# A change to a kernel

A Trainium2 kernel in Tile for eight cores. Each change is traced through the code before it is run; then its result is given, and at the end why.

## The inputs

From the reference program:

~~~python
D_MODEL = 2048
BATCH = 1
SEQ = 256
DEPTH = 1
H_A = 8
KV_A = 2
HPG_A = H_A // KV_A
HD_A = 128
L_CMP = 32
STRIDE_CMP = 16
L_SEL = 64
N_SEL = 8
WIN_A = 512
H_B = 8
KV_B = 2
HPG_B = H_B // KV_B
HD_B = 64
WIN_B = 128
H_C = 4
HD_C = 128
BLK_C = 256
TOPK_C = 3
Q_BLOCK = 128
GATHER_CHUNK = 64
N_GROUPS = 4
EXP_PER_GROUP = 8
N_EXPERTS = N_GROUPS * EXP_PER_GROUP
D_EXPERT = 256
TOPK_EXPERT = 2
LN_EPS = 1e-5
NEG_INF = -1e30
Q_A_W = H_A * HD_A
KV_A_W = 3 * 2 * KV_A * HD_A
GATE_A_W = 3 * H_A
Q_B_W = H_B * HD_B
KV_B_W = KV_B * HD_B
C_W = H_C * HD_C
MERGE_W = 3 * D_MODEL
IN_WIDTHS = (Q_A_W, KV_A_W, GATE_A_W, Q_B_W, KV_B_W, KV_B_W, C_W, C_W, C_W, MERGE_W)
D_IN = sum(IN_WIDTHS)
kernel_name = 'hybrid_nsa_swa_moba_hmoe'
~~~

The reference program's inputs, by name, type and shape, before any split over the cores:

~~~text
x: bfloat16 [1, 256, 2048]
w_in: bfloat16 [1, 2048, 11032]
nsa_cmp_pos: bfloat16 [1, 2, 32, 128]
nsa_cmp_w: bfloat16 [1, 2, 32, 128, 128]
sink_b: bfloat16 [1, 8]
w_br_a: bfloat16 [1, 1024, 2048]
w_br_b: bfloat16 [1, 512, 2048]
w_br_c: bfloat16 [1, 512, 2048]
w_out: bfloat16 [1, 2048, 2048]
ln1_g: bfloat16 [1, 2048]
ln1_b: bfloat16 [1, 2048]
w_group: bfloat16 [1, 2048, 4]
b_group: bfloat16 [1, 4]
w_router: bfloat16 [1, 2048, 32]
b_router: bfloat16 [1, 32]
w_gate: bfloat16 [1, 32, 2048, 256]
w_up: bfloat16 [1, 32, 2048, 256]
w_down: bfloat16 [1, 32, 256, 2048]
ln2_g: bfloat16 [1, 2048]
ln2_b: bfloat16 [1, 2048]
~~~

## The kernel

This version passes the check below. Parts that the changes do not touch are left out, as marked.

~~~python
import contextlib
import numpy as np
import ml_dtypes
from concourse import mybir
import concourse.bass as bass
BF = mybir.dt.bfloat16
F32 = mybir.dt.float32
ACT = mybir.ActivationFunctionType
ALU = mybir.AluOpType
AX = mybir.AxisListType
ds = bass.ds
CORES = ("core_a", "core_b", "hbm")
G8 = [list(range(8))]
ALPHA = 2.0 ** 0.25
EPS = 1e-5
NEG = -1e30
CAP = 64
WBUFS = 12
INF = 4
ENGS = [mybir.EngineType.PE, mybir.EngineType.Activation, mybir.EngineType.DVE, mybir.EngineType.Pool, mybir.EngineType.SP]
def input_shard_spec():
    return {
        "w_br_a": (None, None, CORES),
        "w_br_b": (None, None, CORES),
        "w_br_c": (None, None, CORES),
        "w_out": (None, CORES, None),
        "w_gate": (None, CORES, None, None),
        "w_up": (None, CORES, None, None),
        "w_down": (None, CORES, None, None),
    }
def _const_table():
    i = np.arange(128)
    r, c = i[:, None], i[None, :]
    return np.concatenate([np.eye(128), (r < c % 32) & (r < 32), (r % 32 == c % 32) / 2048.0, r == c // 32], 1).astype(np.float32).astype(ml_dtypes.bfloat16)
def _index_table():
    out = np.zeros((8, 16), np.int32)
    out[:, 0] = [1536, 1792, 2048, 2304, 1024, 1280, 768, 3096]
    out[:, 1] = [2584, 2968, 0, 384, 3352, 3736, 4120, 4504]
    out[:, 2] = [2 + 16, 2 + 16, 2 + 16, 3 + 16, 3 + 16, 3 + 16, 12, 13]
    for pid in range(8):
        for r in range(8):
            m3 = 3 if pid in (2, 3) else 0
            out[pid, 3 + r] = ((pid + r // 2) & (3 - m3)) + (m3 & (r % 3))
    return out
def _scale_table():
# ... lines 46 to 59 left out
def kernel(tc, ins, outs):
    nc = tc.nc
    SYNC = mybir.DependencyInfo(mybir.DependencyClass.Sync, mybir.DependencyReason.DATA)
    cb_d = nc.inline_tensor(_const_table(), name="const_bf_tab")
    tab_d = nc.inline_tensor(_index_table(), name="index_tab")
    sc_d = nc.inline_tensor(_scale_table(), name="scale_tab")
    with contextlib.ExitStack() as es:
        wp = es.enter_context(tc.sbuf_pool(name="wp", bufs=WBUFS))
        one = es.enter_context(tc.sbuf_pool(name="one", bufs=1))
        psp = es.enter_context(tc.psum_pool(name="psp", bufs=8))
        def bank(name, shape, dt=F32):
            return psp.tile(shape, dt, name=name, tag="bank")
        def wtile(name, shape):
            return wp.tile(shape, BF, name=name, tag="w")
# ... lines 74 to 76 left out
        def wload(out, in_, inflight=3):
            if tiny:
                tload(*tiny.pop(0))
            d = nc.sync.dma_start(out=out, in_=in_)
            if len(stream) >= inflight:
                tc.add_manual_dep(d.ins, stream[-inflight].ins.name, SYNC, reason="pace")
            if hold:
                tc.add_manual_dep(d.ins, hold.pop(), SYNC, reason="exchange first")
            stream.append(d)
            return d
        def sload(out, in_):
            nc.scalar.dma_start(out=out, in_=in_)
        def tload(out, in_):
            nc.sync.dma_start(out=out, in_=in_)
        xn = one.tile([128, 2, 2048], BF, name="xn", tag="N")
        xv = ins["x"][0].rearrange("(c p) d -> p c d", p=128)
        cb = one.tile([128, 384], BF, name="cb")
        sload(cb[:, 0:128], cb_d[:, 0:128])
        for c in range(2):
            for hb in range(2):
                sload(xn[:, c, hb * 1024:hb * 1024 + 1024], xv[:, c, hb * 1024:hb * 1024 + 1024])
        idb, tri, blkb = [cb[:, i * 128:i * 128 + 128] for i in range(3)]
        ones = one.tile([128, 128], BF, name="ones")
        nc.gpsimd.memset(ones[:], 0.0)
        nc.gpsimd.memset(ones[0:32], 1.0)
        iot = one.tile([128, CAP, 4], BF, name="iot")
        nc.gpsimd.iota(iot[:], pattern=[[1, CAP], [0, 4]], base=0, channel_multiplier=0, allow_small_or_imprecise_dtypes=True)
        key = one.tile([128, 256], F32, name="key", tag="s3")
        nc.gpsimd.iota(key[:], pattern=[[1, 256]], base=0, channel_multiplier=0, allow_small_or_imprecise_dtypes=True)
        kce = one.tile([128, 15], F32, name="kce")
        nc.gpsimd.iota(kce[:], pattern=[[16, 15]], base=31, channel_multiplier=0, allow_small_or_imprecise_dtypes=True)
        sc = one.tile([128, 12], F32, name="sc")
        class Regs:
            def __init__(self, eng):
                self.pid = eng.partition_id()
                self.made = {}
            def __getattr__(self, k):
                if k not in self.made:
                    sa, pid = nc.s_assert_within, self.pid
                    self.made[k] = {
                        "grp": lambda: sa(pid >> 2, 0, 1),
                        "hlf": lambda: sa(pid >> 1, 0, 3),
                        "par": lambda: sa(pid & 1, 0, 1),
                        "six": lambda: sa((self.hlf + 1) >> 2, 0, 1),
                        "two": lambda: sa((self.hlf + 3) >> 2, 0, 1),
                        "mid": lambda: sa((self.hlf & 1) - self.six, 0, 1),
                        "four": lambda: sa(pid & 3, 0, 3),
                        "third": lambda: sa((pid * 11) >> 5, 0, 2),
                    }[k]()
                return self.made[k]
        def late_sc():
            nc.scalar.dma_start(out=sc[:], in_=sc_d[ds(Regs(nc.scalar).pid, 1), :, :].rearrange("a p f -> p (a f)"))
        rok = sc[:, 5:6]
        def table(eng, pid_, col, lo, hi):
            return eng.value_load(tab_d[ds(pid_, 1), col:col + 1], min_val=lo, max_val=hi)
        rs = Regs(nc.sync)
        pid = rs.pid
        col_a = table(nc.sync, pid, 0, 0, 3096)
        col_b = table(nc.sync, pid, 1, 0, 4504)
        wv = ins["w_in"][0].rearrange("(k p) c -> p k c", p=128)
        wia = wtile("wia", [128, 16, 256])
        for q in range(4):
            wload(wia[:, 4 * q:4 * q + 4], wv[:, 4 * q:4 * q + 4, ds(col_a, 256)], 5)
        lnr = one.tile([4, 4, 512], BF, name="lnr", tag="s7")
        for i, nm in enumerate(("ln1_g", "ln1_b", "ln2_g", "ln2_b")):
            tiny.append((lnr[:, i], ins[nm][0].rearrange("(q f) -> q f", q=4)))
        sel4 = one.tile([4, 128], BF, name="sel4")
        tiny.append((sel4[:], cb_d[0:4, 384:512]))
        snk = one.tile([128, 8], BF, name="snk")
        tiny.append((snk[:], ins["sink_b"][0:1, :].partition_broadcast(128)))
        wib = []
        for q in range(2):
            t = wtile(f"wib{q}", [128, 8, 384])
            for hf in range(2):
                kk = 8 * q + 4 * hf
                wload(t[:, 4 * hf:4 * hf + 4], wv[:, kk:kk + 4, ds(col_b, 384)], INF)
            wib.append(t)
        cw = one.tile([128, 2, 4, 128], BF, name="cw", tag="s4")
        for kv in range(2):
            wload(cw[:, kv], ins["nsa_cmp_w"][0, kv].rearrange("l d e -> d l e")[:, ds(pid * 4, 4), :], INF)
        cp8 = one.tile([8, 128], BF, name="cp8")
        for kv in range(2):
            tiny.append((cp8[kv * 4:kv * 4 + 4, :], ins["nsa_cmp_pos"][0, kv][ds(pid * 4, 4), :]))
        wga = one.tile([128, 16, 24], BF, name="wga")
        wload(wga[:], wv[:, :, 2560:2584], INF)
        def wquarter(t, v, n=16):
            for q in range(0, n, 4):
                wload(t[:, q:q + 4], v[:, q:q + 4], INF)
        wmg = []
        def load_mg(i):
            t = wtile(f"wmg{i}", [128, 16, 256])
            for q in range(0, 16, 4):
                wload(t[:, q:q + 4], wv[:, q:q + 4, ds(4888 + i * 2048 + pid * 256, 256)], INF)
            wmg.append(t)
        load_mg(0)
        rb = one.tile([128, 36], BF, name="rb")
        tiny.append((cb[:, 128:384], cb_d[:, 128:384]))
        tiny.append((rb[:, 0:4], ins["b_group"][0:1, :].partition_broadcast(128)))
        tiny.append((rb[:, 4:36], ins["b_router"][0:1, :].partition_broadcast(128)))
        load_mg(1)
        load_mg(2)
# ... lines 178 to 181 left out
        wbc = one.tile([128, 4, 256], BF, name="wbc")
# ... lines 183 to 187 left out
        cf = one.tile([128, 256], F32, name="cf")
        idf, blk = cf[:, 0:128], cf[:, 128:256]
        wrf = one.tile([128, 8, 2, 32], BF, name="wrf")
        wload(wrf[:], ins["w_router"][0].rearrange("(c p j) e -> p c j e", p=128, j=2), INF)
        wgf = one.tile([128, 8, 2, 4], BF, name="wgf")
        wload(wgf[:], ins["w_group"][0].rearrange("(c p j) e -> p c j e", p=128, j=2), INF)
        wg, wu, wd = [None] * 4, [None] * 4, [None] * 4
        def after(op, n=INF):
            hold.extend([op.ins.name] * n)
        def load_gu(e):
            for nm, lst in (("w_gate", wg), ("w_up", wu)):
                lst[e] = wtile(f"{nm}{e}", [128, 16, 256])
                for q in range(4):
                    pieces.append((lst[e], ins[nm][0, e].rearrange("(k p) c -> p k c", p=128), 4 * q))
        def load_pieces(n):
            for t, v, q in pieces[:n]:
                wload(t[:, q:q + 4], v[:, q:q + 4], INF)
            del pieces[:n]
        pieces = []
        def load_down():
            for e in range(4):
                wd[e] = wtile(f"wdn{e}", [128, 2, 4, 2, 256])
            for h in range(2):
                for e in range(4):
                    v = ins["w_down"][0, e].rearrange("(k p) (q h c) -> p k q h c", p=128, q=4, h=2)
                    for f in range(2):
                        wload(wd[e][:, f, :, h], v[:, f, :, h], INF)
        load_gu(0)
        load_gu(1)
        load_pieces(12)
        late_sc()
        es.enter_context(tc.manual_schedule(engines={mybir.EngineType.PE, mybir.EngineType.Activation,
                                                     mybir.EngineType.DVE, mybir.EngineType.Pool}))
        wrm = one.tile([128, 512], BF, name="wrm", tag="th0")
        nc.vector.memset(wrm[:], 0.0)
        def warm(n, after=None):
            pw_ = bank("pwarm", [128, 512])
            for _ in range(n):
                nc.tensor.matmul(pw_[:], lhsT=wrm[:, 0:128], rhs=wrm[:], start=True, stop=True)
        warm(7)
        rt = Regs(nc.tensor)
        i_qa = table(nc.tensor, rt.pid, 2, 12, 19)
        for k_ in ("grp", "par", "six", "two"):
            getattr(rt, k_)
        xT = one.tile([128, 16, 256], BF, name="xT", tag="X")
        for c in range(2):
            for hb in range(2):
                pt = bank("pxt", [128, 8, 128], BF)
                for j in range(8):
                    k = hb * 8 + j
                    nc.tensor.transpose(pt[:, j, :], xn[:, c, k * 128:(k + 1) * 128], idb)
                dst = xT[:, hb * 8:hb * 8 + 8, c * 128:(c + 1) * 128]
                if hb == 0:
                    nc.vector.tensor_copy(dst, pt[:])
                else:
                    nc.scalar.copy(dst, pt[:])
        bias = one.tile([128, 926], BF, name="bias", tag="s6")
        b_n0, b_n1 = bias[:, 0:128], bias[:, 128:384]
        b_c = [bias[:, 384:399], bias[:, 399:414]]
        b_b1, b_cc = bias[:, 414:670], bias[:, 670:926]
        dist = one.tile([128, 256], F32, name="dist", tag="sg0")
        far = one.tile([128, 256], F32, name="far", tag="sg1")
        def alibi(out, keys, n, t, slope):
            d = dist[:, 0:n]
            nc.vector.tensor_scalar(d, keys, sc[:, t:t + 1], sc[:, slope:slope + 1], op0=ALU.subtract, op1=ALU.mult)
            nc.vector.scalar_tensor_tensor(out, d, NEG, d, op0=ALU.mult, op1=ALU.min)
        def biases():
            alibi(b_n0, key[:, 0:128], 128, 8, 6)
            alibi(b_n1, key[:], 256, 9, 6)
            for i in range(2):
                alibi(b_c[i], kce[:], 15, 8 + i, 6)
            alibi(b_cc, key[:], 256, 10, 7)
            nc.vector.tensor_scalar(far[:], key[:], sc[:, 8:9], NEG, op0=ALU.is_le, op1=ALU.mult)
            nc.vector.tensor_tensor(b_b1, b_n1, far[:], op=ALU.add)
        zs = one.tile([128, 6, 256], BF, name="zs", tag="s5")
        nc.gpsimd.memset(zs[:, 5:6], 0.0)
        zb = one.tile([128, 8, 256], BF, name="zb", tag="zb")
        rv, ra, rp = Regs(nc.vector), Regs(nc.scalar), Regs(nc.gpsimd)
        selx = one.tile([128, 4, 128], BF, name="selx", tag="th1")
        nc.gpsimd.memset(selx[:], 0.0)
        for q in range(4):
            nc.gpsimd.tensor_copy(selx[:, q, 32 * q:32 * q + 32], idb[:, ds(rp.four * 32, 32)])
        om = one.tile([128, 640], BF, name="om")
        nc.gpsimd.memset(om[64:128, 384:640], 0.0)
        onef = one.tile([128, 128], F32, name="onef")
        nc.gpsimd.memset(onef[:], 1.0)
        mhalf = one.tile([128, 1], F32, name="mhalf")
        nc.gpsimd.memset(mhalf[:], -0.5)
        zr = one.tile([128, 24, 256], BF, name="zr", tag="Z")
        zra, zrb = zr[:, 0:16].rearrange("p (r a) t -> p r a t", a=2), zr[:, 16:24]
        cva = one.tile([128, 8, 62], F32, name="cva", tag="s8")
        tg = one.tile([128, 3, 2, 256], BF, name="tg")
        gate_work = [(i, m, q) for i in range(3) for q in range(2) for m in range(2)]
        pgs = {}
        def merge_gates(n):
            for _ in range(n):
                i, m, q = gate_work.pop(0)
                if q == 0:
                    pgs[i, m] = bank("pg", [128, 256])
                for k in range(8 * q, 8 * q + 8):
                    nc.tensor.matmul(pgs[i, m][:], lhsT=wmg[i][:, k, m * 128:(m + 1) * 128], rhs=xT[:, k, :],
                                     start=(k == 0), stop=(k == 15))
                if q == 1:
                    nc.scalar.activation(tg[:, i, m], pgs[i, m][:], ACT.Tanh, scale=0.5)
        def zdyn(b, t0=0, n=256):
            tt = slice(t0, t0 + n) if isinstance(t0, int) else ds(t0, n)
            return zr[:, ds(b, 1), tt].rearrange("p a t -> p (a t)")
        nmx = one.tile([128, 9], F32, name="nmx")
        sm = one.tile([128, 9], F32, name="sm")
        rr = one.tile([128, 9], F32, name="rr")
        widths = [15, 128, 128, 15, 256, 256, 128, 256, 256]
        pb = [one.tile([128, w], BF, name=f"pb{u}") for u, w in enumerate(widths)]
        def pu(u):
            return pb[u][:]
        def logits(ps, b, q, k):
            nc.tensor.matmul(ps, lhsT=idb, rhs=b, start=True, stop=False)
            nc.tensor.matmul(ps, lhsT=q, rhs=k, start=False, stop=True)
        def softmax(u, src):
            nc.scalar.activation(pu(u), src, ACT.Exp, bias=nmx[:, u:u + 1], accum_out=sm[:, u:u + 1])
        def finish(us, gate=None, step=1):
            sl = slice(us[0], us[-1] + 1, step)
            nc.vector.reciprocal(rr[:, sl], sm[:, sl])
            if gate is not None:
                nc.vector.tensor_tensor(rr[:, sl], rr[:, sl], gate, op=ALU.mult)
            for u in us:
                eng = nc.gpsimd if u == 7 else nc.vector
                eng.tensor_scalar(pu(u), pu(u), rr[:, u:u + 1], None, op0=ALU.mult)
        def negmax(sl, src):
            nc.vector.tensor_reduce(nmx[:, sl], src, axis=AX.X, op=ALU.max, negate=True)
        pT = one.tile([128, 11, 128], BF, name="pT", tag="s2")
        tu = [(4, 0), (4, 1), (5, 0), (5, 1), (1, 0), (2, 0), (8, 0), (8, 1), (6, 0), (7, 0), (7, 1)]
        idx = {ub: n for n, ub in enumerate(tu)}
        def transposes(lo, hi, eng):
            pt = bank("ptr", [128, hi - lo, 128], BF)
            for n in range(lo, hi):
                u, kk = tu[n]
                nc.tensor.transpose(pt[:, n - lo, :], pu(u)[:, kk * 128:(kk + 1) * 128], idb)
            eng(pT[:, lo:hi], pt[:])
        with tc.collective(replica_groups=G8, shared_outs=[zr[:], cva[:]], sems=3) as cc:
            pza = [bank(f"pza{j}", [128, 256]) for j in range(2)]
            for k, j in [(k, j) for k in range(12) for j in range(2)] + [(k, j) for j in range(2) for k in range(12, 16)]:
                nc.tensor.matmul(pza[j][:], lhsT=wia[:, k, j * 128:(j + 1) * 128], rhs=xT[:, k, :],
                                 start=(k == 0), stop=(k == 15))
            nc.scalar.mul(zs[:, 0], pza[0][:], sc[:, 0:1])
            nc.vector.tensor_scalar(zs[:, 1], pza[1][:], sc[:, 1:2], None, op0=ALU.mult)
            inc = cc.remote_dma_broadcast_einops(zra, zs[:, 0:2], remote_sem=cc.sems[0], repeat="R p a f -> S p R a f")
            zbsel = []
            zeng = [nc.vector, nc.scalar, nc.gpsimd] * 3
            for r in range(8):
                zbsel.append(table(zeng[r], (rv, ra, rp)[r % 3].pid, 3 + r, 0, 3))
            biases()
            nc.gpsimd.tensor_copy(idf, idb)
            nc.gpsimd.tensor_copy(blk, blkb)
            pzb = [bank(f"pzb{j}", [128, 1, 256]) for j in range(3)]
            for k, j in [(k, j) for k in range(12) for j in range(3)] + [(k, j) for j in range(3) for k in range(12, 16)]:
                nc.tensor.matmul(pzb[j][:, 0, :], lhsT=wib[k // 8][:, k % 8, j * 128:(j + 1) * 128],
                                 rhs=xT[:, k, :], start=(k == 0), stop=(k == 15))
            nc.vector.tensor_scalar(zs[:, 2], pzb[0][:, 0], sc[:, 2:3], None, op0=ALU.mult)
            nc.scalar.mul(zs[:, 3], pzb[1][:, 0], sc[:, 3:4])
            nc.vector.tensor_scalar(zs[:, 4], pzb[2][:, 0], sc[:, 4:5], None, op0=ALU.mult)
            for r in range(8):
                src = zs[:, ds(zbsel[r] + 2, 1), :].rearrange("p a t -> p (a t)")
                (zeng[r].copy if zeng[r] is nc.scalar else zeng[r].tensor_copy)(zb[:, r, :], src)
            inc2 = cc.remote_dma_broadcast_einops(zrb, zb[:], remote_sem=cc.sems[1], rearrange="R p S f -> S p R f")
            lnq = one.tile([128, 4, 512], BF, name="lnq", tag="s8b")
            plns = [bank("pln", [128, 512]) for _ in range(4)]
            for i in range(4):
                nc.tensor.matmul(plns[i][:], lhsT=sel4[:], rhs=lnr[:, i], start=True, stop=True)
            pxo = bank("pxo", [128, 512])
            own = xn[:, ds(rt.grp, 1), :].rearrange("p a c -> p (a c)")
            for q in range(4):
                nc.tensor.matmul(pxo[:], lhsT=selx[:, q], rhs=own[:, q * 512:q * 512 + 512], start=(q == 0), stop=(q == 3))
            pcp = bank("pcp", [128, 8], BF)
            nc.tensor.transpose(pcp[:], cp8[:], idb[0:8, 0:8])
            cpT = one.tile([128, 8], BF, name="cpT")
            nc.scalar.copy(cpT[:], pcp[:])
            cc.wait_inc(cc.sems[0], inc, acquire=[zr[:, 0:16]])
            pcv = bank("pcv", [128, 2, 31])
            for kv in range(2):
                for lq in range(4):
                    nc.tensor.matmul(pcv[:, kv, 0:30], lhsT=cw[:, kv, lq, :],
                                     rhs=zr[:, 8 + 2 * kv:10 + 2 * kv, ds(rt.pid * 4 + lq, 15, step=16)],
                                     start=(lq == 0), stop=(lq == 3))
                for lq in range(4):
                    nc.tensor.matmul(pcv[:, kv, 30:31], lhsT=cw[:, kv, lq, :], rhs=cpT[:, kv * 4 + lq:kv * 4 + lq + 1],
                                     start=(lq == 0), stop=(lq == 3))
            cvs = one.tile([128, 62], F32, name="cvs")
            nc.vector.tensor_copy(cvs[:], pcv[:].rearrange("p a b -> p (a b)"))
            inc3 = cc.remote_dma_broadcast_einops(cva[:], cvs[:], remote_sem=cc.sems[2], repeat="R p f -> S p R f")
            vn = one.tile([128, 4, 2, 128], BF, name="vn", tag="s3")
            pvt = bank("pvt", [128, 2, 2, 128], BF)
            for i, b in ((0, rt.grp + 2), (1, rt.grp + 6)):
                for kk in range(2):
                    nc.tensor.transpose(pvt[:, i, kk, :], zdyn(b, kk * 128, 128), idb)
            nc.scalar.copy(vn[:, 0:2], pvt[:, 0:2])
            pvb = bank("pvb", [128, 2, 64])
            for kk in range(2):
                nc.tensor.matmul(pvb[:, kk, :], lhsT=zr[:, 15, kk * 128:(kk + 1) * 128], rhs=cb[:, ds(rt.grp * 64, 64)], start=True, stop=True)
            nc.scalar.copy(vn[:, 3, :, 0:64], pvb[:])
            pqb = bank("pqb", [64, 256])
            nc.tensor.matmul(pqb[:], lhsT=cb[:, ds(rt.grp * 64, 64)], rhs=zr[:, 14, :], start=True, stop=True)
            kbt = one.tile([64, 256], BF, name="kbt")
            nc.scalar.copy(kbt[:], pqb[:])
            xres = one.tile([128, 2, 256], F32, name="xres", tag="s1")
            nc.scalar.mul(xres[:].rearrange("p h f -> p (h f)"), pxo[:], ALPHA)
            for i in range(4):
                (nc.vector.tensor_copy if i < 3 else nc.scalar.copy)(lnq[:, i], plns[i][:])
            pga = bank("pga", [128, 2, 24])
            for c in range(2):
                for k in range(16):
                    nc.tensor.matmul(pga[:, c, :], lhsT=xT[:, k, c * 128:(c + 1) * 128], rhs=wga[:, k, :],
                                     start=(k == 0), stop=(k == 15))
            ga = one.tile([128, 2, 24], F32, name="ga")
            nc.scalar.activation(ga[:], pga[:], ACT.Tanh, scale=0.5)
            gs = one.tile([128, 2, 3], F32, name="gs")
            nc.vector.tensor_scalar(gs[:], ga[:, :, ds(rv.pid * 3, 3)], 0.5, 0.5, op0=ALU.mult, op1=ALU.add)
            nc.vector.tensor_tensor(gs[:, 0, 0:1], gs[:, 0, 0:1], rok, op=ALU.mult)
            skf = one.tile([128, 2], F32, name="skf")
            nc.vector.tensor_scalar(skf[:, 0:1], snk[:, ds(rv.pid, 1)], 1.0, None, op0=ALU.mult)
            nc.vector.tensor_scalar(skf[:, 1:2], skf[:, 0:1], -1.0, None, op0=ALU.mult)
            pgb = bank("pgb", [128, 2, 4, 128], BF)
            for i in range(2):
                lv = lnq[:, i].rearrange("p (h f j) -> p h j f", h=2, j=2)
                for h in range(2):
                    for j in range(2):
                        nc.tensor.transpose(pgb[:, i, 2 * h + j, :], lv[:, h, j], idb)
            gbf = one.tile([128, 2, 4, 4], F32, name="gbf")
# ... lines 415 to 417 left out
            q0, q1 = zdyn(i_qa, 0, 128), zdyn(i_qa, 128, 128)
            k0, k1 = zdyn(rt.grp), zdyn(rt.grp + 4)
            s1 = bank("s1", [128, 2, 256])
            logits(s1[:, 0, :], b_n1, q1, k0)
            logits(s1[:, 1, :], b_n1, q1, k1)
            negmax(slice(4, 6), s1[:])
            s0 = bank("s0", [128, 2, 128])
            logits(s0[:, 0, :], b_n0, q0, zdyn(rt.grp, 0, 128))
            logits(s0[:, 1, :], b_n0, q0, zdyn(rt.grp + 4, 0, 128))
            pqq = bank("pqq", [64, 256])
            nc.tensor.matmul(pqq[:], lhsT=cb[:, ds(rt.par * 64, 64)], rhs=zdyn(rt.six + 16), start=True, stop=True)
            softmax(4, s1[:, 0, :])
            softmax(5, s1[:, 1, :])
            negmax(slice(1, 3), s0[:])
            softmax(1, s0[:, 0, :])
            softmax(2, s0[:, 1, :])
            qb = one.tile([64, 256], BF, name="qb")
            nc.vector.tensor_copy(qb[:], pqq[:])
            s3 = bank("s3", [128, 256])
            logits(s3[:], b_cc, zdyn(rt.six + 20, nc.s_assert_within(rt.par * 128, 0, 128), 128), zdyn(rt.grp + 21))
            merge_gates(2)
            s2 = bank("s2", [128, 384])
# ... lines 440 to 442 left out
        cvr = one.tile([128, 2, 31], F32, name="cvr")
        nc.vector.tensor_reduce(cvr[:].rearrange("p a b -> p (a b)"), cva[:].rearrange("p r f -> p f r"), axis=AX.X, op=ALU.add)
        kvcT = one.tile([128, 2, 15], BF, name="kvcT")
        for kv in range(2):
            nc.vector.tensor_scalar(kvcT[:, kv, :], cvr[:, kv, ds(rv.grp * 15, 15)], cvr[:, kv, 30:31], None, op0=ALU.add)
        finish((4, 5), gs[:, 1, 1:3])
        s4 = bank("s4", [128, 2, 16])
        logits(s4[:, 0, 0:15], b_c[0], q0, kvcT[:, 0, :])
        logits(s4[:, 1, 0:15], b_c[1], q1, kvcT[:, 0, :])
        negmax(slice(0, 4, 3), s4[:, :, 0:15])
        softmax(0, s4[:, 0, 0:15])
# ... lines 454 to 456 left out
        vcn = one.tile([15, 128], BF, name="vcn")
# ... lines 458 to 468 left out
        pcT = one.tile([15, 2, 128], BF, name="pcT")
# ... lines 470 to 475 left out
        esk = one.tile([128, 2], F32, name="esk")
        nc.scalar.activation(esk[:], nmx[:, 6:8], ACT.Exp, bias=skf[:, 0:1])
        pvt2 = bank("pvt2", [128, 2, 128], BF)
        for kk in range(2):
            nc.tensor.transpose(pvt2[:, kk, :], zdyn(rt.two + 22, kk * 128, 128), idb)
        merge_gates(1)
        po = bank("po", [128, 256])
        for c in range(2):
            mm = []
            for br, u in ((0, 1 + 3 * c), (1, 2 + 3 * c)):
                for kk in range(c + 1):
                    mm.append((vn[:, br, kk, :], pT[:, idx[(u, kk)], :]))
            mm.append((vcn[:], pcT[:, c, :]))
            for n, (l, r) in enumerate(mm):
                nc.tensor.matmul(po[:, c * 128:(c + 1) * 128], lhsT=l, rhs=r, start=(n == 0), stop=(n == len(mm) - 1))
        nc.vector.tensor_copy(om[:, 0:256], po[:])
        nc.vector.tensor_tensor(sm[:, 6:8], sm[:, 6:8], esk[:], op=ALU.add)
        finish((6, 7, 8))
        nc.scalar.copy(vn[:, 2], pvt2[:])
        merge_gates(1)
        transposes(6, 11, nc.vector.tensor_copy)
        oall = one.tile([128, 8, 640], BF, name="oall", tag="R1")
        with tc.collective(replica_groups=G8, shared_outs=[oall[:]], sems=2) as cc:
            inc2 = cc.remote_dma_broadcast_einops(oall[:, :, 0:256], om[:, 0:256], remote_sem=cc.sems[1], repeat="R p f -> S p R f")
            merge_gates(1)
            poc = bank("poc", [128, 128])
            for kk in range(2):
                nc.tensor.matmul(poc[:], lhsT=vn[:, 2, kk, :], rhs=pT[:, idx[(8, kk)], :], start=(kk == 0), stop=(kk == 1))
            nc.vector.tensor_copy(om[:, 256:384], poc[:])
            pob = bank("pob", [64, 256])
            nc.tensor.matmul(pob[:, 0:128], lhsT=vn[:, 3, 0, 0:64], rhs=pT[:, idx[(6, 0)], :], start=True, stop=True)
            for kk in range(2):
                nc.tensor.matmul(pob[:, 128:256], lhsT=vn[:, 3, kk, 0:64], rhs=pT[:, idx[(7, kk)], :], start=(kk == 0), stop=(kk == 1))
            nc.scalar.copy(om[0:64, 384:640], pob[:])
            inc = cc.remote_dma_broadcast_einops(oall[:, :, 256:640], om[:, 256:640], remote_sem=cc.sems[0], repeat="R p f -> S p R f")
            merge_gates(len(gate_work))
            gw = one.tile([128, 16, 36], F32, name="gw")
            cpr = one.tile([128, 2, 36], F32, name="cpr")
            bw = one.tile([128, 16, 36], F32, name="bw", tag="s2")
            cc.wait_inc(cc.sems[1], inc2, acquire=[oall[:, :, 0:256]])
            cc.wait_inc(cc.sems[0], inc, acquire=[oall[:, :, 256:640]])
        mg = one.tile([128, 2, 256], BF, name="mg")
        for m in range(2):
            cs = slice(m * 128, (m + 1) * 128)
            mu = one.tile([128, 3, 256], F32, name=f"mu{m}", tag=("mu", "zb")[m])
            for br in (0, 2, 1):
                pbr = bank("pbr", [128, 256])
                if br == 0:
                    mm = [(wba[:, h, cs], oall[:, h, 0:256]) for h in range(8)]
                elif br == 1:
                    mm = [(wbb[:, h, cs], oall[0:64, h, 384:640]) for h in range(8)]
                else:
                    mm = [(wbc[:, j, cs], oall[:, 2 * j:2 * j + 2, 256:384]) for j in range(4)]
                for n, (l, r) in enumerate(mm):
                    nc.tensor.matmul(pbr[:], lhsT=l, rhs=r, start=(n == 0), stop=(n == len(mm) - 1))
                nc.vector.scalar_tensor_tensor(mu[:, br], tg[:, br, m], 1.0, pbr[:], op0=ALU.add, op1=ALU.mult)
                if br == 2:
                    nc.gpsimd.tensor_tensor(mu[:, 0], mu[:, 0], mu[:, 2], op=ALU.add)
            nc.vector.tensor_tensor(mg[:, m], mu[:, 0], mu[:, 1], op=ALU.add)
        for i, t in ((0, gw), (1, bw)):
            gb_ = gbf[:, i].rearrange("p q a -> p (q a)").unsqueeze(2)
            nc.gpsimd.tensor_tensor(t[:, :, 0:4], wgf[:].rearrange("p c j e -> p (c j) e"), gb_.to_broadcast([128, 16, 4]), op=ALU.mult)
            nc.gpsimd.tensor_tensor(t[:, :, 4:36], wrf[:].rearrange("p c j e -> p (c j) e"), gb_.to_broadcast([128, 16, 32]), op=ALU.mult)
        def partial_half(nm, ysrc, h, lhs, rhs, early=False, add=False):
            pps_ = [bank(nm, [128, 2, 256]) for _ in range(4)]
            def mms(s2_, a, m):
                for q in range(4):
                    nc.tensor.matmul(pps_[s2_][32 * q:32 * q + 32, a], lhsT=lhs(m, 2 * s2_ + a), rhs=rhs(m, q, h),
                                     start=(m == 0), stop=(m == 1))
# ... lines 545 to 561 left out
        def send_half(cc, ysrc, ydst, h):
            return cc.remote_dma_broadcast_einops(ydst[:, h], ysrc[:, h], remote_sem=cc.sems[h], rearrange="R p S f -> S p R f")
        sq = one.tile([128, 256], F32, name="sq")
        def sum_half(nm, ydst, h):
            pys = bank(nm + "s", [128, 256])
            for r in range(8):
                nc.tensor.matmul(pys[:], lhsT=idb, rhs=ydst[:, h, r], start=(r == 0), stop=(r == 7))
            return pys
        def moment_half(pst, st, h):
            nc.tensor.matmul(pst[:], lhsT=blk, rhs=st[:, h], start=(h == 0), stop=(h == 1))
        def moments(nm, pst):
            nmean = one.tile([128, 1], F32, name=nm + "nmean")
            nc.vector.tensor_scalar(nmean[:], pst[:, 0:1], -1.0, None, op0=ALU.mult)
            var = one.tile([128, 1], F32, name=nm + "var")
            nc.vector.scalar_tensor_tensor(var[:], nmean[:], pst[:, 0:1], pst[:, 1:2], op0=ALU.mult, op1=ALU.add)
            nc.vector.tensor_scalar(var[:], var[:], 0.0, EPS, op0=ALU.max, op1=ALU.add)
            rstd = one.tile([128, 1], F32, name=nm + "rstd")
            nc.gpsimd.tensor_tensor(rstd[:], var[:], mhalf[:], op=ALU.pow)
            return nmean[:], rstd
        y1 = one.tile([128, 2, 8, 256], BF, name="y1", tag="N")
        ya1 = one.tile([128, 2, 8, 256], BF, name="ya1", tag="R2")
        with tc.collective(replica_groups=G8, shared_outs=[ya1[:]], sems=2) as cc:
            incs = []
            for h in range(2):
                last = partial_half("pw", y1, h, lambda m, s_: mg[:, m, 32 * s_:32 * s_ + 32],
                             lambda m, q, h: wo[:, m, q * 512 + h * 256:q * 512 + h * 256 + 256], h == 0)
                incs.append(send_half(cc, y1, ya1, h))
            after(last)
            load_gu(2)
            load_gu(3)
            load_pieces(8)
            for i, t in ((0, gw), (1, bw)):
                nc.vector.tensor_reduce(cpr[:, i], t[:].rearrange("p c e -> p e c"), axis=AX.X, op=ALU.add)
            warm(6)
            pcs = bank("pcs", [128, 72])
            nc.tensor.matmul(pcs[:], lhsT=onef[:], rhs=cpr[:].rearrange("p a b -> p (a b)"), start=True, stop=True)
            csum = one.tile([128, 36], F32, name="csum")
            nc.vector.tensor_scalar(csum[:], pcs[:, 0:36], 1.0 / 2048, None, op0=ALU.mult)
            crow = one.tile([128, 36], F32, name="crow")
            nc.vector.tensor_tensor(crow[:], pcs[:, 36:72], rb[:], op=ALU.add)
            for h in range(2):
                cc.wait_inc(cc.sems[h], incs[h], acquire=[ya1[:, h]])
        z1 = one.tile([128, 2, 256], F32, name="z1", tag="s3")
        zg = one.tile([128, 2, 256], F32, name="zg", tag="s5")
        zT = one.tile([128, 2, 2, 128], F32, name="zT", tag="s2")
        st1 = one.tile([128, 2, 2], F32, name="st1")
        plg = bank("plg", [128, 36])
        def z_half(h, pys):
            nc.vector.scalar_tensor_tensor(z1[:, h], pys[:], 0.5, xres[:, h], op0=ALU.mult, op1=ALU.add,
                                           accum_out=st1[:, h, 0:1])
            nc.scalar.activation(sq[:], z1[:, h], ACT.Square, accum_out=st1[:, h, 1:2])
            nc.gpsimd.tensor_tensor(zg[:, h], z1[:, h], lnq[:, 0, h * 256:(h + 1) * 256], op=ALU.mult)
        def zt_half(h):
            pzt = bank("pzt", [128, 2, 128])
            zv = z1[:, h].rearrange("p (f j) -> p j f", j=2)
            for j in range(2):
                nc.tensor.transpose(pzt[:, j, :], zv[:, j], idf)
            nc.vector.tensor_copy(zT[:, h], pzt[:])
        def logit_half(h):
            for j in range(2):
                for q in range(4):
                    nc.tensor.matmul(plg[32 * q:32 * q + 32, :], lhsT=zT[:, h, j, 32 * q:32 * q + 32], rhs=gw[:, 4 * q + 2 * h + j, :],
                                     start=(h == 0 and j == 0), stop=(h == 1 and j == 1))
        z_half(0, sum_half("l1", ya1, 0))
        warm(2)
        zt_half(0)
        pys = sum_half("l1", ya1, 1)
# ... lines 629 to 636 left out
        slg = one.tile([128, 36], F32, name="slg")
# ... lines 638 to 640 left out
        def bc(ap, n):
            return ap.unsqueeze(len(ap.shape)).to_broadcast(list(ap.shape) + [n])
        def small(nm, w, dt=F32):
            return one.tile([128, w], dt, name=nm)
        x1b = one.tile([128, 2, 256], BF, name="x1b", tag="x1b")
        t1 = one.tile([128, 2, 256], F32, name="t1", tag="s4")
        xall = one.tile([128, 2, 8, 256], BF, name="xall", tag="R1")
        cwr = one.tile([128, 8, 32], BF, name="cwr")
        x1f = one.tile([128, 2, 256], F32, name="x1f", tag="s1")
        with tc.collective(replica_groups=G8, shared_outs=[xall[:], cwr[:]], sems=3) as cc:
            incs = []
            def centre(h, gain, zg_, t_, nm_, eng=nc.vector):
                eng.scalar_tensor_tensor(t_[:, h], gain[:, h * 256:h * 256 + 256], nm_, zg_[:, h], op0=ALU.mult, op1=ALU.add)
            def shift(eng, h, t_, bias_, rstd_, out_):
                return eng.scalar_tensor_tensor(out_[:, h], t_[:, h], rstd_[:], bias_[:, h * 256:h * 256 + 256], op0=ALU.mult, op1=ALU.add)
            def send_x(h):
                incs.append(cc.remote_dma_broadcast_einops(xall[:, h], x1b[:, h], remote_sem=cc.sems[h], repeat="R p f -> S p R f"))
            centre(0, lnq[:, 0], zg, t1, nmean)
            centre(1, lnq[:, 0], zg, t1, nmean)
# ... lines 660 to 700 left out
            cc.wait_inc(cc.sems[2], inc3, acquire=[cwr[:]])
        warm(20)
        sel = one.tile([128, 8, 4], BF, name="sel")
        nc.vector.tensor_scalar(sel[:], cwr[:, :, ds(rv.pid * 4, 4)], 0.0, None, op0=ALU.is_gt)
        pps = bank("pps", [128, 8, 4])
        nc.tensor.matmul(pps[:], lhsT=tri, rhs=sel[:], start=True, stop=False)
        for s_ in range(7):
            nc.tensor.matmul(pps[:, s_ + 1:], lhsT=ones, rhs=sel[:, s_:s_ + 1].to_broadcast([128, 7 - s_, 4]), start=False, stop=(s_ == 6))
        pos = one.tile([128, 8, 4], F32, name="pos")
        nc.vector.tensor_scalar(pos[:], sel[:], -4096.0, 4096.0, op0=ALU.mult, op1=ALU.add)
        posb = one.tile([128, 8, 4], BF, name="posb")
        nc.vector.tensor_tensor(posb[:], pos[:], pps[:], op=ALU.add)
        cw4 = one.tile([128, 8, 4], BF, name="cw4")
        nc.vector.tensor_copy(cw4[:], cwr[:, :, ds(rv.pid * 4, 4)])
        iot4 = iot[:]
        def slots(posb_):
            gt = one.tile([128, 8, CAP, 4], BF, name="gt", tag="s7")
            for hf in range(2):
                ss = slice(4 * hf, 4 * hf + 4)
                nc.vector.tensor_tensor(gt[:, ss], iot4.unsqueeze(1).to_broadcast([128, 4, CAP, 4]),
                                        posb_[:, ss].unsqueeze(2).to_broadcast([128, 4, CAP, 4]), op=ALU.is_equal)
            gwt = one.tile([32, 8, 4, CAP], BF, name="gwt", tag="zb")
            nc.gpsimd.tensor_tensor(gwt[:].rearrange("p s e c -> p s c e"), gt[0:32],
                                    cw4[0:32].unsqueeze(2).to_broadcast([32, 8, CAP, 4]), op=ALU.mult)
            return gt, gwt
        def gather(gt):
            xg = one.tile([128, 16, 4 * CAP], BF, name="xg", tag="X")
# ... lines 728 to 746 left out
        most = one.tile([128, 1], F32, name="most")
        nc.vector.tensor_reduce(most[:], pct[:], axis=AX.X, op=ALU.max)
        mosti = one.tile([128, 1], mybir.dt.int32, name="mosti")
        nc.vector.tensor_copy(mosti[:], most[:])
        warm(3)
        xg = gather(gt)
        yg = one.tile([128, 2, 2, 4, 256], BF, name="yg", tag="N")
        aT = one.tile([128, 2, 2, 2 * CAP], BF, name="aT")
        korder = [4 * q + 2 * h + j for h in range(2) for q in range(4) for j in range(2)]
        def gate_up(pr, mid=None):
# ... lines 757 to 765 left out
            th = one.tile([128, 256], F32, name=f"th{pr}", tag=f"th{pr}")
            nc.scalar.activation(th[:], pgu[0][:], ACT.Tanh, scale=0.5)
            sg = one.tile([128, 256], F32, name=f"sg{pr}", tag=f"sg{pr}")
            nc.vector.scalar_tensor_tensor(sg[:], th[:], 1.0, pgu[0][:], op0=ALU.add, op1=ALU.mult)
            a_ = one.tile([128, 256], BF, name=f"a{pr}")
            nc.vector.tensor_tensor(a_[:], sg[:], pgu[1][:], op=ALU.mult)
            return a_
        def act_t(pr, a_):
            pat = bank("pat", [128, 2, 128], BF)
            for f in range(2):
                nc.tensor.transpose(pat[:, f], a_[:, f * 128:f * 128 + 128], idb)
            nc.vector.tensor_copy(aT[:, pr], pat[:])
# ... lines 778 to 793 left out
        def slots_t(gwt, tag=None):
            pgT = bank("pgT", [128, 2, 8, 32], BF)
            for pr in range(2):
                for s_ in range(8):
                    nc.tensor.transpose(pgT[:, pr, s_, :], gwt[:, s_, 2 * pr:2 * pr + 2, :].rearrange("p e s -> p (e s)"), idb[0:32, 0:32])
            gT = one.tile([128, 2, 8, 32], BF, name="gT", tag=tag or "gT")
            nc.scalar.copy(gT[:], pgT[:])
            return gT
# ... lines 802 to 804 left out
        y2 = one.tile([128, 2, 8, 256], BF, name="y2", tag="Z")
        ya2 = one.tile([128, 2, 8, 256], BF, name="ya2", tag="R2")
        def scatter(h):
            partial_half("pyc", y2, h, lambda pr, s_: gT[:, pr, s_, :], lambda pr, q, h: yg[:, pr, h, q])
        def overflow(hs):
            with tc.If(nmost > CAP):
                ov = one.tile([128, 4096], BF, name="ov", tag="X")
# ... lines 812 to 820 left out
                acc = one.tile([CAP, 2, 256], F32, name="acc", tag="s3")
                rgm = one.tile([128, 4], F32, name="rgm", tag="ga")
# ... lines 823 to 826 left out
                xc = one.tile([128, 8, 128], BF, name="xc", tag="zb")
                tho = one.tile([CAP, 2, 256], F32, name="tho", tag="s5")
                for p in range(256 // CAP - 1):
                    nc.vector.tensor_scalar(posx[:, :, 4 * p:4 * p + 4], posb[:], -float(CAP * (p + 1)), None, op0=ALU.add)
                with tc.For_i(0, nc.s_assert_within(((nmost + (CAP - 1)) >> 6) * 4 - 4, 0, npx)) as n:
                    e = nc.s_assert_within(n & 3, 0, 3)
                    nc.vector.tensor_tensor(gto, iot4[:, :, 0].unsqueeze(1).to_broadcast([128, 8, CAP]),
                                            posx[:, :, ds(n, 1)].to_broadcast([128, 8, CAP]), op=ALU.is_equal)
                    for s_ in range(8):
                        nc.vector.tensor_tensor(gtm[:, s_], gto[:, s_].unsqueeze(1).to_broadcast([128, 4, CAP]),
                                                rgm[:].unsqueeze(2).to_broadcast([128, 4, CAP]), op=ALU.mult)
                    nc.vector.tensor_tensor(gwo, gto[0:32], cw4[0:32, :, ds(e, 1)].to_broadcast([32, 8, CAP]), op=ALU.mult)
                    nc.vector.memset(acc[:], 0.0)
                    with tc.For_i(0, 4) as hj:
                        hh, jj = nc.s_assert_within(hj >> 1, 0, 1), nc.s_assert_within(hj & 1, 0, 1)
                        nc.vector.tensor_copy(xc[:], xall[:, ds(hh, 1), :, ds(jj * 128, 128)].rearrange("p a s f -> p (a s) f"))
                        px = bank("px", [128, 4, CAP])
                        for s_ in range(8):
                            nc.tensor.matmul(px[:], lhsT=xc[:, s_], rhs=gtm[:, s_], start=(s_ == 0), stop=(s_ == 7))
                        nc.vector.tensor_copy(xgo, px[:])
                        for g, nm in enumerate(("w_gate", "w_up")):
                            src = ins[nm][0, ds(e, 1)].rearrange("a (q r) c -> r (a q) c", q=4)
                            nc.sync.dma_start(out=wgu[:, g], in_=src[ds(hj * 128, 128)])
                        pgu = bank("pgu", [CAP, 2, 256])
                        for q in range(4):
# ... lines 852 to 861 left out
                    for q in range(4):
                        src = ins["w_down"][0, ds(e, 1)].rearrange("a (f r) c -> r (a f) c", f=2)
                        nc.sync.dma_start(out=wdo[:], in_=src[:, :, q * 512:q * 512 + 512])
                        for f in range(2):
                            nc.tensor.matmul(pdo[:], lhsT=aTo[:, f], rhs=wdo[:, f], start=(f == 0), stop=(f == 1))
                        nc.scalar.copy(yx[:, q], pdo[:])
                    with tc.For_i(0, 8) as s_:
                        pgo = bank("pgo", [CAP, 32], BF)
                        nc.tensor.transpose(pgo[:], gwo[:, ds(s_, 1)].rearrange("p a c -> p (a c)"), idb[0:32, 0:32])
                        nc.scalar.copy(gTo, pgo[:])
                        pso = bank("pso", [128, 2, 256])
                        for q in range(4):
                            nc.tensor.matmul(pso[32 * q:32 * q + 32], lhsT=gTo, rhs=yx[:, q], start=True, stop=True)
                        dst = y2[:, hs, ds(s_, 1)].rearrange("p h a f -> p h (a f)")
                        nc.vector.tensor_tensor(dst, dst, pso[:, hs], op=ALU.add)
        with tc.collective(replica_groups=G8, shared_outs=[ya2[:]], sems=2) as cc:
# ... lines 878 to 892 left out
        z2 = one.tile([128, 2, 256], F32, name="z2", tag="s3")
        z2g = one.tile([128, 2, 256], F32, name="z2g", tag="s5")
        st2 = one.tile([128, 2, 2], F32, name="st2")
        for h in range(2):
            pys = pys0 if h == 0 else sum_half("l2", ya2, 1)
            nc.vector.scalar_tensor_tensor(z2[:, h], x1f[:, h], ALPHA, pys[:], op0=ALU.mult, op1=ALU.add, accum_out=st2[:, h, 0:1])
            nc.scalar.activation(sq[:], z2[:, h], ACT.Square, accum_out=st2[:, h, 1:2])
            nc.gpsimd.tensor_tensor(z2g[:, h], z2[:, h], lnq[:, 2, h * 256:(h + 1) * 256], op=ALU.mult)
            if h == 0:
                pst2 = bank("l2p", [128, 2])
            moment_half(pst2, st2, h)
        nmean2, rstd2 = moments("l2", pst2)
        ob = one.tile([128, 2, 256], BF, name="ob", tag="x1b")
        t2 = one.tile([128, 2, 256], F32, name="t2", tag="s4")
        oa = one.tile([128, 2, 8, 256], BF, name="oa", tag="R1")
        with tc.collective(replica_groups=G8, shared_outs=[oa[:]], sems=2) as cc:
# ... lines 909 to 911 left out
            for h in range(2):
                nc.vector.scalar_tensor_tensor(ob[:, h], t2[:, h], rstd2[:], lnq[:, 3, h * 256:h * 256 + 256], op0=ALU.mult, op1=ALU.add)
                incs.append(cc.remote_dma_broadcast_einops(oa[:, h], ob[:, h], remote_sem=cc.sems[h], repeat="R p f -> S p R f"))
            for h in range(2):
                cc.wait_inc(cc.sems[h], incs[h], acquire=[oa[:, h]])
# ... lines 917 to 922 left out
~~~

## The check

Each version is built for the chip and then run in the instruction-level simulator with its race detector on. The run must end, and the outputs must be finite and agree with the reference within bounds. A version can fail by a data race, a semaphore race, a deadlock, NaN or inf, wrong values, a read of memory that it has not written, or a refusal by the build. The simulator fills memory that was never written with NaN and refuses most reads of bytes that still belong to an earlier tile. Tile gives a tile its slot at its first write; tiles of one tag take their slots in the order in which the code first writes them, while other ready work may be reordered; a deadlock over slots is found when the kernel is built.

## Change 1, to the kernel above

~~~diff
--- before.py
+++ after.py
@@ -124,8 +124,6 @@
                         "third": lambda: sa((pid * 11) >> 5, 0, 2),
                     }[k]()
                 return self.made[k]
-        def late_sc():
-            nc.scalar.dma_start(out=sc[:], in_=sc_d[ds(Regs(nc.scalar).pid, 1), :, :].rearrange("a p f -> p (a f)"))
         rok = sc[:, 5:6]
         def table(eng, pid_, col, lo, hi):
             return eng.value_load(tab_d[ds(pid_, 1), col:col + 1], min_val=lo, max_val=hi)
@@ -215,7 +213,6 @@
         load_gu(0)
         load_gu(1)
         load_pieces(12)
-        late_sc()
         es.enter_context(tc.manual_schedule(engines={mybir.EngineType.PE, mybir.EngineType.Activation,
                                                      mybir.EngineType.DVE, mybir.EngineType.Pool}))
         wrm = one.tile([128, 512], BF, name="wrm", tag="th0")
@@ -224,6 +221,12 @@
             pw_ = bank("pwarm", [128, 512])
             for _ in range(n):
                 nc.tensor.matmul(pw_[:], lhsT=wrm[:, 0:128], rhs=wrm[:], start=True, stop=True)
+        rv, ra, rp = Regs(nc.vector), Regs(nc.scalar), Regs(nc.gpsimd)
+        nc.scalar.dma_start(out=sc[:], in_=sc_d[ds(ra.pid, 1), :, :].rearrange("a p f -> p (a f)"))
+        zbsel = []
+        zeng = [nc.vector, nc.scalar, nc.gpsimd] * 3
+        for r in range(8):
+            zbsel.append(table(zeng[r], (rv, ra, rp)[r % 3].pid, 3 + r, 0, 3))
         warm(7)
         rt = Regs(nc.tensor)
         i_qa = table(nc.tensor, rt.pid, 2, 12, 19)
@@ -254,15 +257,13 @@
         def biases():
             alibi(b_n0, key[:, 0:128], 128, 8, 6)
             alibi(b_n1, key[:], 256, 9, 6)
-            for i in range(2):
-                alibi(b_c[i], kce[:], 15, 8 + i, 6)
             alibi(b_cc, key[:], 256, 10, 7)
             nc.vector.tensor_scalar(far[:], key[:], sc[:, 8:9], NEG, op0=ALU.is_le, op1=ALU.mult)
             nc.vector.tensor_tensor(b_b1, b_n1, far[:], op=ALU.add)
+        biases()
         zs = one.tile([128, 6, 256], BF, name="zs", tag="s5")
         nc.gpsimd.memset(zs[:, 5:6], 0.0)
         zb = one.tile([128, 8, 256], BF, name="zb", tag="zb")
-        rv, ra, rp = Regs(nc.vector), Regs(nc.scalar), Regs(nc.gpsimd)
         selx = one.tile([128, 4, 128], BF, name="selx", tag="th1")
         nc.gpsimd.memset(selx[:], 0.0)
         for q in range(4):
@@ -331,11 +332,8 @@
             nc.scalar.mul(zs[:, 0], pza[0][:], sc[:, 0:1])
             nc.vector.tensor_scalar(zs[:, 1], pza[1][:], sc[:, 1:2], None, op0=ALU.mult)
             inc = cc.remote_dma_broadcast_einops(zra, zs[:, 0:2], remote_sem=cc.sems[0], repeat="R p a f -> S p R a f")
-            zbsel = []
-            zeng = [nc.vector, nc.scalar, nc.gpsimd] * 3
-            for r in range(8):
-                zbsel.append(table(zeng[r], (rv, ra, rp)[r % 3].pid, 3 + r, 0, 3))
-            biases()
+            for i in range(2):
+                alibi(b_c[i], kce[:], 15, 8 + i, 6)
             nc.gpsimd.tensor_copy(idf, idb)
             nc.gpsimd.tensor_copy(blk, blkb)
             pzb = [bank(f"pzb{j}", [128, 1, 256]) for j in range(3)]
@@ -353,10 +351,7 @@
             plns = [bank("pln", [128, 512]) for _ in range(4)]
             for i in range(4):
                 nc.tensor.matmul(plns[i][:], lhsT=sel4[:], rhs=lnr[:, i], start=True, stop=True)
-            pxo = bank("pxo", [128, 512])
-            own = xn[:, ds(rt.grp, 1), :].rearrange("p a c -> p (a c)")
-            for q in range(4):
-                nc.tensor.matmul(pxo[:], lhsT=selx[:, q], rhs=own[:, q * 512:q * 512 + 512], start=(q == 0), stop=(q == 3))
+            warm(2)
             pcp = bank("pcp", [128, 8], BF)
             nc.tensor.transpose(pcp[:], cp8[:], idb[0:8, 0:8])
             cpT = one.tile([128, 8], BF, name="cpT")
@@ -388,8 +383,6 @@
             nc.tensor.matmul(pqb[:], lhsT=cb[:, ds(rt.grp * 64, 64)], rhs=zr[:, 14, :], start=True, stop=True)
             kbt = one.tile([64, 256], BF, name="kbt")
             nc.scalar.copy(kbt[:], pqb[:])
-            xres = one.tile([128, 2, 256], F32, name="xres", tag="s1")
-            nc.scalar.mul(xres[:].rearrange("p h f -> p (h f)"), pxo[:], ALPHA)
             for i in range(4):
                 (nc.vector.tensor_copy if i < 3 else nc.scalar.copy)(lnq[:, i], plns[i][:])
             pga = bank("pga", [128, 2, 24])
@@ -592,7 +585,13 @@
             load_pieces(8)
             for i, t in ((0, gw), (1, bw)):
                 nc.vector.tensor_reduce(cpr[:, i], t[:].rearrange("p c e -> p e c"), axis=AX.X, op=ALU.add)
-            warm(6)
+            pxo = bank("pxo", [128, 512])
+            own = xn[:, ds(rt.grp, 1), :].rearrange("p a c -> p (a c)")
+            for q in range(4):
+                nc.tensor.matmul(pxo[:], lhsT=selx[:, q], rhs=own[:, q * 512:q * 512 + 512], start=(q == 0), stop=(q == 3))
+            xres = one.tile([128, 2, 256], F32, name="xres", tag="s1")
+            nc.scalar.mul(xres[:].rearrange("p h f -> p (h f)"), pxo[:], ALPHA)
+            warm(2)
             pcs = bank("pcs", [128, 72])
             nc.tensor.matmul(pcs[:], lhsT=onef[:], rhs=cpr[:].rearrange("p a b -> p (a b)"), start=True, stop=True)
             csum = one.tile([128, 36], F32, name="csum")
~~~

### Trace

1. The diff, hunk by hunk.
- `late_sc` is removed, definition and call. It loaded `sc` on the ACT queue.
- After `warm` is defined: `rv, ra, rp` are created, `sc` is loaded with `ra.pid`, and the eight `zbsel` table loads run. All of this now stands behind `manual_schedule`.
- `biases()` loses its two `b_c` lines and is called before `zs`. The old `rv, ra, rp` line goes.
- Inside the first collective the `zbsel` block and `biases()` go, and two `alibi(b_c[i], ...)` calls stand there.
- The `pxo` bank, `own` (a view of `xn`, tag "N") and its four matmuls leave the first collective, replaced by `warm(2)`.
- `xres` (tag "s1") and its ACT multiply leave the first collective.
- In the `ya1` collective, after both `partial_half` calls, `pxo`, `own`, the matmuls, `xres` and `warm(2)` replace `warm(6)`.

2. The `sc` load. Does anything read `sc` before it is written? The first reader in program order is now `biases()`, through `sc[:, t:t + 1]` in `alibi`. The line `nc.scalar.dma_start(out=sc[:], in_=sc_d[ds(ra.pid, 1), ...` stands before `warm(7)`, hence before `biases()`. `ra` is bound one line earlier. Tile places the wait on the DMA between the write and the DVE read. Closed.

3. The early `zbsel`. Its values are registers from `value_load` on DVE, ACT and Pool, read from `tab_d`, an inline tensor. For r = 0 the engine is `nc.vector` with `rv.pid`; r = 4 gives `nc.scalar` with `ra.pid`; r = 7 gives `nc.scalar` with `ra.pid`, since 7 % 3 = 1. Engine and register owner match each time. The consumer `zeng[r]` in the `zb` loop uses the same names, still bound by then. `rp` is used by `selx` later and `rv` by `gs` later. Closed.

4. The early `biases()`. Operands: `key` comes from Pool iota before; `bias`, `dist` and `far` are created just above. `b_b1` reads `b_n1` and `far`, both written inside the same function. The two late `alibi(b_c[i], kce[:], 15, 8 + i, 6)` calls write columns 384 to 398 and 399 to 413, and the readers `logits(s4[:, 0, 0:15], b_c[0], ...)` come after the collective. `dist` is rewritten by the late calls on the same engine; Tile tracks the read and the rewrite. Nothing remains open there.

5. Banks in the first collective. `pwarm` in place of `pxo`: four `pln` banks stay held until the `lnq` copies. `pwarm` has no reader, so it frees once its matmuls end. `pcp` frees at `nc.scalar.copy(cpT[:], pcp[:])`, `pcv` at the `cvs` copy, `pvt` at the `vn[:, 0:2]` copy, `pvb` and `pqb` at theirs. `pln` is held from the left, four of eight, and the copies of the others come before the `lnq` copies with no dependence on them. The replaced `pxo` held its bank longer, so this place is easier than before.

6. The moved `pxo`. Its operands are `selx` (tag "th1") and `xn` (tag "N"). Does `selx` survive? The other printed "th1" writer is `th1` in `gate_up`, which is called after the `ya1` collective in the code, so `selx` is still held. `xres` takes tag "s1", whose later printed tile is `x1f`, created later; `xres` is read in `z_half` after the new write. Both hold.

7. Does `xn` survive to the new read? `xn = one.tile([128, 2, 2048], BF, name="xn", tag="N")` sits in the pool `one` with `bufs=1`, so tag "N" has one slot of 8192 bytes per partition. `y1 = one.tile([128, 2, 8, 256], BF, name="y1", tag="N")` has the same tag and size. `y1` is created before the `ya1` collective, and `partial_half("pw", y1, h, ...)` passes it as `ysrc`. The copy lines of `partial_half` are left out, but `send_half(cc, y1, ya1, h)` reads `ysrc[:, h]` right after each call, so `partial_half` writes `y1[:, h]`; its returned `last` is an instruction. Those are `y1`'s first writes.

8. What `y1`'s first write needs: the slot of "N", freed only after all accessors of `xn`. Before the change the last accessor was the `pxo` matmul in the first collective. Now it is the `pxo` matmul after the `partial_half` loop. So the first copy into `y1` waits for the four `pxo` matmuls, with `lhsT=selx[:, q], rhs=own[:, q * 512:...]`.

9. Can PE reach those matmuls first? PE, ACT, DVE and Pool are under `manual_schedule`, so PE keeps program order: the h = 0 group, the h = 1 group, then `pxo`. Each `partial_half` takes `pps_ = [bank(nm, [128, 2, 256]) for _ in range(4)]`, and each bank is 2 × 256 × 4 = 2048 bytes, one full bank. h = 0 takes four and h = 1 takes four, which is all of `bufs=8`. `pxo = bank("pxo", [128, 512])` is the ninth and needs one of these banks released.

10. Who releases it? The evacuation of `pps_` into `y1[:, 0]`, since `y1` is what the partial products are for. That evacuation waits for the "N" slot, held by `xn` until the `pxo` matmuls have read `xn` into the array. The circle: `pxo` matmul waits for one of the `pw` banks; each of them waits for its copy into `y1`; the copy waits for the release of `xn`; the release waits for the `pxo` matmul. Hidden variants of the copy (engine, order, intermediate staging) could relax the bank side only, and even then the slot side orders the first write of `y1` behind a reader that comes after it in the code, with `send_half` between them.

11. Could the run instead read overwritten bytes? Slot release is tied to all accessors of `xn`, so `y1` is not placed over a tile that still has a reader ahead; the program stalls rather than reads foreign bytes. A data race is excluded on the same ground.

12. Remaining place: `xres` feeds `z_half`, after the collective, so its order would be sound if the slot were free. `warm(2)` in place of the six is harmless, as `pwarm` is never read.

13. Weighing. Steps 2 to 6 and 12 close. Steps 7 to 10 leave one fault, certain on any schedule that keeps the written PE order: the last read of `xn` was moved behind the first write of `y1`, which shares its single slot, and the eight banks shut the only way round. The forecast is a deadlock over slots, likely found while the kernel is built, before any value is computed.

Verdict before the run: it deadlocks (chance of passing: 3 in 100).

### Result

The version deadlocked.

~~~text
concourse.bass_interp.DeadlockException: Deadlock detected!
Tile y1_955 (needed by I-991, InstTensorCopy from kernel.py::553) is waiting for a slot of tag 'N' of pool 'one' (bufs=1); all of that tag's slots are held by xn_103.
Tile pxo_1119 (needed by I-1120, InstMatmult from kernel.py::591) is waiting for a slot of tag 'bank' of pool 'psp' (bufs=8); all of that tag's slots are held by pw_1032, pw_1033, pw_1034, pw_1035, pw_959, pw_960, pw_961, pw_962.
If the tiles on a line above must be live at the same time, raise bufs= for their tag or give some of them another tag.
Core 0, ins I-1017, InstTensorCopy from kernel.py::553 deadlocked waiting for instruction I-991, InstTensorCopy from kernel.py::553 to start in instruction I-1017
Core 0, ins I-1030, InstTensorCopy from kernel.py::551 deadlocked waiting for instruction I-1004, InstTensorCopy from kernel.py::551 to start in instruction I-1030
Core 0, ins I-1031, InstRemoteDMABroadcastHostgenTriggerAnt from kernel.py::556 deadlocked waiting for instruction I-991, InstTensorCopy from kernel.py::553 to complete in instruction I-1031
Core 0, ins I-1031, InstRemoteDMABroadcastHostgenTriggerAnt from kernel.py::556 deadlocked waiting for instruction I-1004, InstTensorCopy from kernel.py::551 to complete in instruction I-1031
Core 0, ins I-1031, InstRemoteDMABroadcastHostgenTriggerAnt from kernel.py::556 deadlocked waiting for instruction I-1017, InstTensorCopy from kernel.py::553 to complete in instruction I-1031
Core 0, ins I-1031, InstRemoteDMABroadcastHostgenTriggerAnt from kernel.py::556 deadlocked waiting for instruction I-1030, InstTensorCopy from kernel.py::551 to complete in instruction I-1031
Core 0, ins I-1052, InstTensorCopy from kernel.py::553 deadlocked waiting for instruction I-1017, InstTensorCopy from kernel.py::553 to start in instruction I-1052
Core 0, ins I-1069, InstTensorCopy from kernel.py::551 deadlocked waiting for instruction I-1030, InstTensorCopy from kernel.py::551 to start in instruction I-1069
[cut]
~~~

## Trying a fix

Steps 8 to 10 found it: `y1_955` (I-991) waits for tag 'N' held by `xn_103`; `pxo_1119` (I-1120) waits for banks held by `pw_959` to `pw_962` and `pw_1032` to `pw_1035`. The last `xn` read must precede both `partial_half` calls; the printed start of that collective suffices.

~~~diff
--- before.py
+++ after.py
@@ -576,4 +576,10 @@
         with tc.collective(replica_groups=G8, shared_outs=[ya1[:]], sems=2) as cc:
             incs = []
+            pxo = bank("pxo", [128, 512])
+            own = xn[:, ds(rt.grp, 1), :].rearrange("p a c -> p (a c)")
+            for q in range(4):
+                nc.tensor.matmul(pxo[:], lhsT=selx[:, q], rhs=own[:, q * 512:q * 512 + 512], start=(q == 0), stop=(q == 3))
+            xres = one.tile([128, 2, 256], F32, name="xres", tag="s1")
+            nc.scalar.mul(xres[:].rearrange("p h f -> p (h f)"), pxo[:], ALPHA)
             for h in range(2):
                 last = partial_half("pw", y1, h, lambda m, s_: mg[:, m, 32 * s_:32 * s_ + 32],
@@ -586,10 +592,4 @@
             for i, t in ((0, gw), (1, bw)):
                 nc.vector.tensor_reduce(cpr[:, i], t[:].rearrange("p c e -> p e c"), axis=AX.X, op=ALU.add)
-            pxo = bank("pxo", [128, 512])
-            own = xn[:, ds(rt.grp, 1), :].rearrange("p a c -> p (a c)")
-            for q in range(4):
-                nc.tensor.matmul(pxo[:], lhsT=selx[:, q], rhs=own[:, q * 512:q * 512 + 512], start=(q == 0), stop=(q == 3))
-            xres = one.tile([128, 2, 256], F32, name="xres", tag="s1")
-            nc.scalar.mul(xres[:].rearrange("p h f -> p (h f)"), pxo[:], ALPHA)
             warm(2)
             pcs = bank("pcs", [128, 72])
~~~

The four `pxo` matmuls now precede every write of `y1`, so tag "N" can be freed. `pxo` plus eight `pw` banks makes nine, but the ACT multiply into `xres` stands before the evacuations and frees the ninth. Left-out users of tags "s1" or "th1" are the remaining risk; the message names no tile waiting on either, so it weighs little. Chance of passing: 91 in 100.

The patched version passed the check.

The run confirms that with the four `pxo` matmuls and the `xres` multiply ahead of both `partial_half` calls both slot waits are gone, in the check only, not on a chip. The patch cures the fault. It gives up filling the wait behind the sends with the `pxo` matmuls and the `xres` multiply; of the block that change 1 put there only `warm(2)` stays. "must precede both `partial_half` calls" is too strict: after the first call four banks are left, so `pxo` could run there, untested.

## Why change 1 failed

The rule is that a tag with `bufs=1` passes to its next tile only after every access to the tile that holds it, wherever in the code that access stands. It comes from Tile's release, which depends on all accessors. Before the change the last reader of `xn`, the `pxo` matmuls, stood in the first collective, far ahead of `y1`, when banks could still be freed for it.

On a chip. The build stops while the instructions are being ordered, so no program exists and nothing reaches a chip.

The trace in hindsight. The forecast was right, and by the real cause. Step 8 decided it, with steps 9 and 10 closing the circle through the banks; the message bears out what step 10 inferred from the left-out part of `partial_half`. Step 5's account of the banks rests on printed lines, and its conclusion, that the place is easier than before, is not contradicted: the patched version keeps `warm(2)` there and passes.

Step 13 says "the eight banks shut the only way round". That holds: the `pxo` matmuls read only `selx` and `xn`, so with a free bank PE could run them although the copies and both `send_half` calls stand earlier in the code. The slot order that the last sentence of step 10 says would remain is then only a wait, not a deadlock by itself.

To carry over. When the last access to a tile is moved later in a Tile kernel, check whether it still precedes the first write of the tile that takes over its slot. If it does not, check that nothing it needs, a PSUM bank included, waits for that write, directly or through an instruction ahead of it on its engine.
